# A change to a kernel

A Trainium2 kernel in Tile. Each change is traced through the code before it is run; then its result is given, and at the end why.

## The inputs

From the reference program:

~~~python
D_MODEL = 1024
BATCH = 1
SEQ = 2048
DEPTH = 1
D_INNER = 2 * D_MODEL
CONV_WIDTH = 4
EPS = 1e-6
LRU_WIDTH = D_INNER // 4
LRU_HEADS = 8
LRU_HEAD_DIM = LRU_WIDTH // LRU_HEADS
LRU_C = 8.0
HG_WIDTH = D_INNER // 4
HG_HEAD_DIM = 128
HG_HEADS = HG_WIDTH // HG_HEAD_DIM
HG_CHUNK = 64
SSD_WIDTH = D_INNER // 2
SSD_HEAD_DIM = 64
SSD_HEADS = SSD_WIDTH // SSD_HEAD_DIM
SSD_GROUPS = 2
SSD_STATE = 128
SSD_CHUNK = 128
SSD_CONV_DIM = SSD_WIDTH + 2 * SSD_GROUPS * SSD_STATE
SPLIT_SIZES = (LRU_WIDTH, LRU_WIDTH,
               HG_WIDTH, HG_WIDTH, HG_WIDTH, HG_WIDTH,
               SSD_WIDTH, SSD_CONV_DIM, SSD_HEADS)
N_IN = sum(SPLIT_SIZES)
kernel_name = "hybrid_rglru_hgrn2_ssd_parallel_heads"
_first_inputs = setup_inputs
_narrow_inputs = setup_inputs
~~~

The reference program's inputs, by name, type and shape:

~~~text
x: float32 [1, 2048, 1024]
c: float32 [1, 1024]
norm_w: float32 [1, 1024]
w_ada: float32 [1, 1024, 3072]
b_ada: float32 [1, 3072]
w_in: float32 [1, 1024, 5648]
lru_conv_w: float32 [1, 4, 512]
lru_conv_b: float32 [1, 512]
lru_wa: float32 [1, 8, 64, 64]
lru_ba: float32 [1, 8, 64]
lru_wx: float32 [1, 8, 64, 64]
lru_bx: float32 [1, 8, 64]
lru_lambda: float32 [1, 512]
hg_lb_logits: float32 [1, 512]
hg_norm_w: float32 [1, 512]
ssd_conv_w: float32 [1, 4, 1536]
ssd_conv_b: float32 [1, 1536]
ssd_dt_bias: float32 [1, 16]
ssd_a_log: float32 [1, 16]
ssd_d: float32 [1, 16]
ssd_norm_w: float32 [1, 1024]
w_out: float32 [1, 2048, 1024]
final_norm_w: float32 [1024]
~~~

## The kernel

This version passes the check below. Parts that the changes do not touch are left out, as marked.

~~~python
import itertools
from contextlib import ExitStack
import concourse.bass as bass
import concourse.tile as tile
from concourse import mybir
from concourse._compat import with_exitstack
F32 = mybir.dt.float32
F32R = mybir.dt.float32r
BF16 = mybir.dt.bfloat16
U8 = mybir.dt.uint8
AF = mybir.ActivationFunctionType
ALU = mybir.AluOpType
MUL, ADD, SUB, MAX, MIN = ALU.mult, ALU.add, ALU.subtract, ALU.max, ALU.min
PSUM = bass.MemoryType.PSUM
DRAM = bass.MemoryType.DRAM
P = 128
D = 1024
KT = D // P
T = 2048
TB = 512
NTB = T // TB
EPS = 1e-6
C_LX, C_LG, C_HQ, C_HF, C_HI, C_HG, C_SZ, C_SX, C_DT = (
    0, 512, 1024, 1536, 2048, 2560, 3072, 4096, 5632)
_COLS = {}
# ... lines 26 to 28 left out
                  ("hlb", 4), ("hnw", 4), ("scw", 48), ("scb", 12),
                  ("snw", 8), ("sd", 8)):
    _COLS[_name] = (_n, _w)
    _n += _w
NCOL = _n
NTMP = 32
NW = 8
PROG = ("X0 D0 w0 D1 D2 S0 U8 A0 Q0 U1 C0 D3 R0 W0 A1 U1 C1 H00 D4 A2 M00 C2 H01 w1 W1 D5 A3 M01 C3 H02 D6 A4 M02 C4 H03 X1 "
        "A5 M03 C5 H04 D7 A6 M04 C6 H05 S1 M05 H06 Q1 A7 R1 M06 C7 H10 H07 B K M10 H11 M11 H12 M07 H13 M12 H14 M13 "
        "H15 M14 H16 M15 H17 E M16 M17")
LW = 4
BW = (4, 1)
L0 = 0.01
@with_exitstack
def trunk(ctx, tc, x, x_t, w_mod, w_gate, w_in, w_out, wa, wx, cols, rows, ident_in,
          tri_in, masks_in, onehot_in, out):
    nc = tc.nc
    V, S, G, PE = nc.vector, nc.scalar, nc.gpsimd, nc.tensor
    cpool = ctx.enter_context(tc.tile_pool(name="cpool", bufs=1))
    dpool = ctx.enter_context(tc.tile_pool(name="dpool", bufs=1, space=DRAM))
    ps_mm = ctx.enter_context(tc.tile_pool(name="ps_mm", bufs=3, space=PSUM))
    ps_sc = ctx.enter_context(tc.tile_pool(name="ps_sc", bufs=2, space=PSUM))
    ps_oy = ctx.enter_context(tc.tile_pool(name="ps_oy", bufs=1, space=PSUM))
    ps_ms = ctx.enter_context(tc.tile_pool(name="ps_ms", bufs=2, space=PSUM))
    def bank(pool, tag, name, shape=(P, TB)):
        return pool.tile(list(shape), F32, tag=tag, name=name)
    def act(o, i, f, **kw):
        S.activation(o, i, f, **kw)
    def tt(e, o, a, b, op):
        e.tensor_tensor(o, a, b, op=op)
    def stt(o, a, s, b, op0, op1):
        V.scalar_tensor_tensor(o, a, s, b, op0=op0, op1=op1)
    ident = cpool.tile([P, P], F32, name="ident")
    nc.sync.dma_start(ident, ident_in)
    col = cpool.tile([P, NCOL], F32, name="col")
    nc.sync.dma_start(col, cols)
    def cc(name, i=0, n=1):
        s = _COLS[name][0]
        return col[:, s + i:s + i + n]
    ones = cpool.tile([P, P], F32, name="ones")
    V.memset(ones, 1.0)
    tri = cpool.tile([P, P], F32, name="tri")
    maskd = cpool.tile([P, 32], F32, name="maskd")
    masks = cpool.tile([P, 5, 32], U8, name="masks")
    rowp = cpool.tile([P, 32], F32, name="rowp")
    ohf = cpool.tile([P, 2, 8], F32, name="ohf")
    wab = cpool.tile([P, 2, 4, P], F32, name="wab")
    gsc = cpool.tile([P, 2, 8], F32, name="gsc")
    omlb = cpool.tile([P, 2, 4], F32, name="omlb")
    cpos = cpool.tile([P, 2, 4], F32, name="cpos")
    aneg = cpool.tile([P, 16], F32, name="aneg")
    cond = cpool.tile([P, 8], F32, name="cond")
    condz = cpool.tile([P, 8, 32], F32, name="condz")
    dhalf = cpool.tile([P, 8], F32, name="dhalf")
    halo = cpool.tile([P, 16, 3], F32, name="halo")
    lcar = cpool.tile([P, 4], F32, name="lcar")
    epsc = cpool.tile([P, 3], F32, name="epsc")
    ssq = cpool.tile([P, 3, 16], F32, name="ssq")
    rstd = cpool.tile([P, 3, 16], F32, name="rstd")
    yscr = [dpool.tile([4, P, 16, P], F32, name=f"yscr{i}") for i in range(NTB)]
    hp = ctx.enter_context(tc.tile_pool(name="hp", bufs=16))
    wp = ctx.enter_context(tc.tile_pool(name="wp", bufs=NW))
    tp = ctx.enter_context(tc.tile_pool(name="tp", bufs=2))
    ph1 = ExitStack()
    hpool = ph1.enter_context(tc.tile_pool(name="hpool", bufs=1))
    def tmp(name, shape=(P, TB), dt=F32, bufs=None):
        n = 1
        for d_ in shape[1:]:
            n *= d_
        if n * (2 if dt == BF16 else 4) >= 2048 and bufs is None:
            return tp.tile(list(shape), dt, tag="t", name=name, bufs=NTMP)
        kw = {} if bufs is None else {"bufs": bufs}
        return tp.tile(list(shape), dt, tag=name, name=name, **kw)
    def softplus(o, i, n, a_=None):
        e = tmp("sp_e", (P, n), bufs=1)
        w = tmp("sp_w", (P, n), bufs=1)
        z = tmp("sp_z", (P, n), bufs=1)
        p = tmp("sp_p", (P, n), bufs=1)
        stt(e, i, -1.0, i, MUL, MIN)
        (a_ or act)(e, e, AF.Exp)
        V.tensor_scalar(w, e, 2.0, None, op0=ADD)
        V.reciprocal(w, w)
# ... lines 111 to 113 left out
        V.tensor_scalar(p, w, ks[10], ks[9], op0=MUL, op1=ADD)
        for k in range(8, -1, -1):
            tt(V, p, p, w, MUL)
            V.tensor_scalar(p, p, ks[k], None, op0=ADD)
        stt(p, p, 2.0, z, MUL, MUL)
        stt(o, i, 0.0, p, MAX, ADD)
    def split(hi, lo, raw, eng=G, dep=None):
        after(S.activation(hi, raw, AF.Copy), None if eng is V else dep)
        after(eng.tensor_tensor(lo, raw, hi, op=SUB), dep if eng is V else None)
    NOSYNC = mybir.DependencyInfo(mybir.DependencyClass.NoSync, mybir.DependencyReason.DATA)
    def after(ins, name):
        if name is not None:
            tc.add_manual_dep(ins.ins, name, NOSYNC, reason="slot")
    last = [None]
    def sact(o, i, f, **kw):
        d_ = S.activation(o, i, f, **kw)
        after(d_, last[0])
        last[0] = d_.ins.name
    class Blocks:
        def __init__(self):
            self.todo, self.free, self.dep = [], NW, None
        def pump(self):
            while self.todo and self.todo[0].slots <= self.free:
                b = self.todo.pop(0)
                self.free -= b.slots
                b.load(self.dep)
        def retire(self, b, name):
            self.free += b.slots
            self.dep = name
            self.pump()
    blocks = Blocks()
    wts = {}
    class OBlock:
        slots = 2
        def __init__(self, k, pool=None, tag=None, dep=None):
            self.k, self.pool, self.tag = k, pool, tag
            if pool is wp:
                blocks.todo.append(self)
            else:
                self.load(dep)
        def load(self, dep):
            k, w = self.k, []
            for hl in range(2):
                if self.pool is not None:
                    t_ = self.pool.tile([P, D], F32R, tag=self.tag, name="wo")
                    w.append([t_[:, 0:TB], t_[:, TB:D]])
                else:
                    w.append([tmp("wo", (P, TB), F32R) for _ in range(2)])
            for nn in range(2):
                hi, lo = w[0][nn], w[1][nn]
                raw = tmp("rawo")
                d_ = nc.sync.dma_start(raw, w_out[k * P:(k + 1) * P, nn * TB:(nn + 1) * TB])
                after(d_, dep)
                if k >= 8:
                    act(hi, raw, AF.Copy, scale=cc("snw", k - 8))
# ... lines 169 to 172 left out
    class WBlock:
        slots = 2
        def __init__(self, c0, uses):
            self.c0, self.uses, self.raw = c0, uses, {}
            blocks.todo.append(self)
        def alloc(self):
            self.hl = [wp.tile([P, KT, P], F32R, tag="w", name="w") for _ in range(2)]
        def fetch(self, kh, dep=None):
            raw = self.raw[kh] = tmp("raw", (P, KT // 2, P))
            d_ = nc.sync.dma_start(raw, w_in[kh * 512:(kh + 1) * 512, self.c0:self.c0 + P]
                                   .rearrange("(k p) c -> p k c", p=P))
            after(d_, dep)
        def parts(self, kh, dep=None, e=G):
            ks = slice(4 * kh, 4 * kh + 4)
            split(self.hl[0][:, ks], self.hl[1][:, ks], self.raw[kh], e, dep)
        def load(self, dep):
            self.alloc()
            for kh in range(2):
                self.fetch(kh, dep)
                self.parts(kh)
        def used(self, name):
            self.uses -= 1
            if self.uses == 0:
                blocks.retire(self, name)
    class TBlock(WBlock):
        def alloc(self):
            self.hl = [Halves([None, None]), Halves([None, None])]
        def parts(self, kh, dep=None, e=G):
            hi, lo = [tmp("wt", (P, KT // 2, P), F32R) for _ in range(2)]
            self.hl[0].ts[kh], self.hl[1].ts[kh] = hi, lo
            split(hi, lo, self.raw[kh], e, dep)
        def used(self, name):
            pass
    class Halves:
        def __init__(self, ts):
            self.ts = ts
        def __getitem__(self, ix):
            return self.ts[ix[1] // 4][:, ix[1] % 4, :]
    class VBlock(WBlock):
        slots = 4
        def load(self, dep):
# ... lines 214 to 218 left out
            for kh in range(2):
                hi, lo = [wp.tile([P, KT // 2, 264], F32R, tag="w", name="vw") for _ in range(2)]
# ... lines 221 to 229 left out
    def load_x(tb, ts=None):
        r = []
        for k in range(KT):
            t_ = ts[k // 2][:, k % 2] if ts else tmp("xt")
            nc.sync.dma_start(t_, x_t[k * P:(k + 1) * P, tb * TB:(tb + 1) * TB])
            r.append(t_)
        return r
    def rsqrt_cols(st):
        sact(st, st, AF.Sqrt, scale=1.0 / D, bias=epsc[:, 0:1])
        V.reciprocal(st, st)
        return st
    def norm_stats(tb):
        st = tmp("xst", (P, 2, 4), bufs=2)
        for n in range(2):
            for i in range(4):
                r0 = tb * TB + i * P
                xr = tmp("xr")
                nc.sync.dma_start(xr, x[r0:r0 + P, n * TB:(n + 1) * TB])
                act(xr, xr, AF.Square, accum_out=st[:, n, i:i + 1])
        tt(V, st[:, 0], st[:, 0], st[:, 1], ADD)
        return st[:, 0]
    def norm_sum(xs, sqs):
        a = sqs[0][:, 0]
        for k in range(KT):
            sq = sqs[k // 2][:, k % 2]
            act(sq, xs[k], AF.Square)
            if k > 0:
                d_ = V.tensor_tensor(a, a, sq, op=ADD)
        return a, d_.ins.name
    def norm_cols(a):
        ps = bank(ps_ms, "ms", "ps_ss")
        for i in range(4):
            PE.matmul(ps[:, i:i + 1], a[:, i * P:(i + 1) * P], ones[:, 0:1], start=True, stop=True)
        st = tmp("xsc", (P, 4), bufs=2)
        sact(st, ps[:, 0:4], AF.Sqrt, scale=1.0 / D, bias=epsc[:, 0:1])
        V.reciprocal(st, st)
        return st
    def norm_rows(st):
        ps = bank(ps_ms, "ms", "ps_rb")
        for i in range(4):
            PE.matmul(ps[:, i * P:(i + 1) * P], st[:, i:i + 1].to_broadcast([P, P]), ident, start=True, stop=True)
        rb = tmp("rb")
        act(rb, ps, AF.Copy)
        return rb
    def h_pre(xs, rb, k):
        stt(xs[k], xs[k], gsc[:, 1, k:k + 1], rb, MUL, MUL)
    def h_tile(xs, k, dep=None):
        ht = hp.tile([P, 2, TB], F32R, tag="h", name="ht")
        d_ = S.activation(ht[:, 0], xs[k], AF.Identity, bias=gsc[:, 0, k:k + 1])
        after(d_, dep)
        stt(ht[:, 1], xs[k], gsc[:, 0, k:k + 1], ht[:, 0], ADD, SUB)
        return ht, d_.ins.name
    PASSES = ((0, 0), (0, 1), (1, 0))
    def proj_mm(ps, b, ht, k):
        for n, (wl, hl) in enumerate(PASSES):
            d_ = PE.matmul(ps, b.hl[wl][:, k, :], ht[:, hl, :], start=(k == 0 and n == 0),
                           stop=(k == KT - 1 and n == 2))
        return d_.ins.name
    def v_mm(ps, b, ht, k, c):
        for n, (hl, wl) in enumerate(PASSES):
            d_ = PE.matmul(ps[:, 0:264], ht[:, hl, c * P:(c + 1) * P], b.vw[k // 4][wl][:, k % 4, :],
                           start=(k == 0 and n == 0), stop=(k == KT - 1 and n == 2))
        return d_.ins.name
    h_use = {}
    def p_proj(b, hts, name, done):
        st = {}
        def piece(k):
            if k == 0:
                st["ps"] = bank(ps_mm, "mm", name)
            u = proj_mm(st["ps"], b, hts[k], k)
            h_use[id(hts[k])] = u
            if k == KT - 1:
                done(st["ps"])
                b.used(u)
        return [lambda k=k: piece(k) for k in range(KT)]
    def p_v(b, hts, v, dtr, p):
        st = {}
        def piece(c, k0):
            if k0 == 0:
                st["ps"] = bank(ps_mm, "mm", "ps_v")
            for k in (k0, k0 + 1):
                u = v_mm(st["ps"], b, hts[k], k, c)
            if k0 == KT - 2:
                v_out(st["ps"], v, dtr, p, c)
                b.used(u)
        return [lambda c=c, k=k: piece(c, k) for c in range(4) for k in range(0, KT, 2)]
    def v_out(ps, v, dtr, p, c):
        act(v[0][:, c], ps[:, 0:P], AF.Copy)
        act(v[1][:, c], ps[:, P:2 * P], AF.Copy)
        act(dtr[:, c, 8 * p:8 * p + 8], ps[:, 256:264], AF.Copy)
    def weave(pieces, branches):
        n = sum(c for _, c in branches)
# ... lines 322 to 335 left out
    VBL, WBL = [], []
# ... lines 337 to 340 left out
    for half in range(2):
        for p in range(2):
            if half == 0 and p == 0:
                WBL += [WBlock(C_HF, 2), WBlock(C_HQ, 2), TBlock(C_HG, 2)]
                blocks.todo.clear()
                blocks.free -= 4
            VBL.append(VBlock(p, 8))
            for h in (2 * p, 2 * p + 1):
                for c0 in (C_HF, C_HQ, C_HG):
                    if half == 1 or h > 0:
                        WBL.append(WBlock(c0 + h * P, 2))
        for g in range(2):
            for n in range(2):
                WBL.append(WBlock(C_SX + 1024 + 256 * n + g * P, 2))
            for j in range(4):
                WBL.append(WBlock(C_SX + (4 * g + j) * P, 2))
                WBL.append(WBlock(C_SZ + (4 * g + j) * P, 2))
        for i in range(4):
            WBL.append(WBlock(C_LX + i * P, 2))
            WBL.append(WBlock(C_LG + i * P, 2))
    for k in (4, 5, 10, 11):
        OBlock(k, wp, "w")
    mas, mws = {}, {}
    def mod_dma(j):
        mws[j] = []
        for q in range(4):
            wt = tmp("wta", (P, 2, 2 * P))
            nc.sync.dma_start(wt, w_mod[j, :, q * TB:(q + 1) * TB].rearrange("p (k c) -> p k c", k=2))
            mws[j].append(wt)
    def mod_mm(j):
        psm = bank(ps_ms, "ms", "psm")
        for k in range(KT):
            r = k % 4
            PE.matmul(psm[32 * r:32 * r + 32, 0:2 * P], condz[:, k, :], mws[j][k // 2][:, k % 2],
                      start=k < 4, stop=k >= 4)
        mas[j] = tmp("macc")
        act(mas[j][:, 0:2 * P], psm[:, 0:2 * P], AF.Copy)
    def mod_col(j):
        ma = mas.pop(j)
        psm = bank(ps_ms, "ms", "psm")
        for i in range(2):
            PE.matmul(psm[:, i:i + 1], ma[:, i * P:(i + 1) * P], ones[:, 0:1], start=True, stop=True)
        stt(gsc[:, 1, j:j + 1], psm[:, 1:2], 1.0, cc("b_scale", j), ADD, ADD)
        tt(V, gsc[:, 1, j:j + 1], gsc[:, 1, j:j + 1], cc("norm_w", j), MUL)
        tt(V, gsc[:, 0, j:j + 1], psm[:, 0:1], cc("b_shift", j), ADD)
    G.memset(wab, 0.0)
    G.memset(halo, 0.0)
    G.memset(lcar, 0.0)
    tc_pe = tc.manual_schedule(engines={mybir.EngineType.PE})
    tc_pe.__enter__()
    sel = hpool.tile([P, 2, 8], F32R, name="sel")
    def consts(dep):
        mf = tmp("mf", (P, 6, 32), bufs=1)
        for d_, s_ in ((mf, masks_in), (ohf, onehot_in), (tri, tri_in)):
            after(nc.sync.dma_start(d_, s_), dep)
        for gi, wsrc in ((0, wa), (1, wx)):
            for hh in range(2):
                after(nc.sync.dma_start(wab[hh * 64:(hh + 1) * 64, gi, :, hh * 64:(hh + 1) * 64],
                                        wsrc.rearrange("(t two) i j -> two i t j", two=2)[hh]), dep)
        after(nc.sync.dma_start(rowp, rows[0:1, 0:32].to_broadcast([P, 32])), dep)
        V.tensor_copy(maskd, mf[:, 0])
        V.tensor_copy(masks, mf[:, 1:6])
        V.tensor_copy(sel, ohf)
    def early():
        e4 = tmp("e4", (P, 4), bufs=1)
        p4 = tmp("p4", (P, 4), bufs=1)
        cs4 = tmp("cs4", (P, 4), bufs=1)
        tt(V, e4, cc("hlb", 0, 4), cc("hlb", 0, 4), MAX)
        tt(V, e4, cc("hlb", 0, 4), e4, SUB)
        sact(e4, e4, AF.Exp)
        V.reciprocal(p4, e4)
        tt(V, p4, e4, p4, MUL)
        V.tensor_copy(cs4, p4)
        tt(V, omlb[:, 0], cs4, p4, SUB)
        V.tensor_scalar(omlb[:, 1], omlb[:, 0], -1.0, 1.0, op0=MUL, op1=ADD)
        V.tensor_scalar(e4, cc("lam", 0, 4), -1.0, None, op0=MUL)
        softplus(cpos[:, 1], e4, 4, sact)
        V.tensor_scalar(cpos[:, 1], cpos[:, 1], 8.0, None, op0=MUL)
        V.tensor_scalar(cpos[:, 0], cpos[:, 1], -1.0, None, op0=MUL)
        V.tensor_scalar(dhalf, cc("sd", 0, 8), 0.5, None, op0=MUL)
# ... lines 421 to 424 left out
    for h in range(4):
        st = hpool.tile([P, P], F32, name=f"hst{h}")
        hst.append(st)
    for j in range(8):
        sst.append(hpool.tile([P, P], F32, name=f"sst{j}"))
    ssb = hpool.tile([P, 8, P], F32, name="ssb")
    G.memset(ssb, 0.0)
    def conv(ps, wi, wname, bname, i):
        raw = tmp("craw", (P, TB + 3))
        act(raw[:, 0:3], halo[:, wi, :], AF.Copy)
        act(raw[:, 3:], ps, AF.Copy)
        a = tmp("cacc")
        act(a, ps, AF.Identity, scale=cc(wname, 4 * i + 3), bias=cc(bname, i))
        act(halo[:, wi, :], ps[:, TB - 3:TB], AF.Copy)
        for k in range(3):
            stt(a, raw[:, k:k + TB], cc(wname, 4 * i + k), a, MUL, ADD)
        return a, raw[:, 0:TB]
    def put_y(tb, kt, y):
        nc.scalar.dma_start(yscr[tb][:, :, kt, :].rearrange("t p n -> p t n"),
                          y.rearrange("p (t n) -> p t n", n=P))
    def stats(acc, fam, tb):
        yield
        pq = bank(ps_ms, "ms", "pq")
        for i in range(4):
            PE.matmul(pq[:, i:i + 1], acc[:, i * P:(i + 1) * P], ones[:, 0:1], start=True, stop=True)
        act(ssq[:, fam, 4 * tb:4 * tb + 4], pq[:, 0:4], AF.Copy)
        yield
    evac = [None]
    def hg_f(ps_f, h):
        f = tmp("hg_f")
        K = tmp("hg_k")
        after(S.activation(f, ps_f, AF.Sigmoid), evac[0])
        act(K, ps_f, AF.Sigmoid, scale=-1.0)
        V.tensor_scalar(f, f, omlb[:, 1, h:h + 1], omlb[:, 0, h:h + 1], op0=MUL, op1=ADD)
        return f, K
    def hg_q(ps_q, f, h):
        QQ = tmp("hg_q", (P, 2, TB), bufs=4)
        q = QQ[:, 0]
        after(S.activation(q, ps_q, AF.Sigmoid), evac[0])
        stt(q, q, omlb[:, 1, h:h + 1], ps_q, MUL, MUL)
        tt(G, QQ[:, 1], q, f, MUL)
        return QQ
    def hg_g(ps_g, h):
        gs = tmp("hg_g")
        after(S.activation(gs, ps_g, AF.Sigmoid), evac[0])
        stt(gs, gs, cc("hnw", h), ps_g, MUL, MUL)
        return gs
    def hgrn(h, tbs, fq, vs, acc, first):
# ... lines 473 to 477 left out
        def blocks32(out, mv, rs=range(4), w=32, sh=0):
            for n in range(2):
                for c in range(4):
                    for r in rs:
                        o = c * P + 32 * r
                        PE.matmul(out(n, c, r), Ks[n][:, o:o + 32], mv[n][..., o + sh:o + sh + 32],
                                  start=True, stop=True)
        def at(bk, slot):
            return lambda n, c, r: bk[32 * r:32 * r + 32, slot, 4 * n + c]
        def pick(li, src):
            V.copy_predicated(sq, masks[:, li, :].unsqueeze(1).to_broadcast(B8), src)
        for li in range(7):
# ... lines 490 to 501 left out
            elif li == 3:
                b2 = bank(ps_sc, "sc", "ps_sB", (P, 2, 8, 32))
                blocks32(at(b2, 0), Qs)
                pick(1, b1[:, 0])
# ... lines 506 to 508 left out
            elif li == 5:
                b3 = bank(ps_sc, "sc", "ps_sB", (P, 2, 8, 32))
                blocks32(at(b3, 0), Qs, (0, 2), 32, 32)
                pick(3, b2[:, 0])
# ... lines 513 to 516 left out
                for r in (0, 2):
                    act(ssb[32 * r:32 * r + 32, :, 32 * r + 32:32 * r + 64], b3[32 * r:32 * r + 32, 0], AF.Copy)
            else:
                pC = bank(ps_ms, "ms", "ps_sC", (P, 8, 64))
                for n in range(2):
                    for c in range(4):
                        o = c * P
                        PE.matmul(pC[0:64, 4 * n + c], Ks[n][:, o:o + 64], Qs[n][:, o + 64:o + P],
                                  start=True, stop=True)
                act(ssb[0:64, :, 64:P], pC[0:64], AF.Copy)
            yield LW
            for n in range(2):
                Qv = Qs[n].rearrange("p (b two m) -> p b two m", two=2, m=m)
                Kv = Ks[n].rearrange("p (b two m) -> p b two m", two=2, m=m)
                Tv = Tm[n].rearrange("p (b two) -> p b two", two=2)
                tt(V, Qv[:, :, 1, :], Qv[:, :, 1, :], Tv[:, :, 0:1].to_broadcast([P, nb, m]), MUL)
                tt(V if li < 2 else G, Kv[:, :, 0, :], Kv[:, :, 0, :],
                   Tv[:, :, 1:2].to_broadcast([P, nb, m]), MUL)
                Tn = tmp(f"hg_t{li}", (P, nb), bufs=2)
                tt(V, Tn, Tv[:, :, 0], Tv[:, :, 1], MUL)
                Tm[n] = Tn
        kts = []
        for n in range(2):
            pk = bank(ps_ms, "ms", "ps_kt", (P, 4, P))
            for c in range(4):
                PE.transpose(pk[:, c], Ks[n][:, c * P:(c + 1) * P], ident)
            kt = tmp("hg_kt", (P, 4, P))
            act(kt, pk, AF.Copy)
            kts.append(kt)
        yield 2
        pkvs = []
        for n, tb in enumerate(tbs):
            pkv = bank(ps_ms, "ms", "ps_kv", (P, 4, P))
            for c in range(4):
                PE.matmul(pkv[:, c], kts[n][:, c], vs[tb][:, c], start=True, stop=True)
            pkvs.append(pkv)
        yield 2
        st = hst[h]
        for n, tb in enumerate(tbs):
            v, gs, f, pkv = vs[tb], GS[n], Fs[n], pkvs[n]
            po = bank(ps_oy, "oy", "ps_o", (P, 4, P))
            for c in range(4):
                ci = 4 * tb + c
                PE.matmul(po[:, c], v[:, c], ssb[:, 4 * n + c], start=True, stop=ci == 0)
                if ci == 0:
                    V.tensor_copy(st, pkv[:, c])
                else:
                    PE.matmul(po[:, c], st, Qs[n][:, c * P:(c + 1) * P], start=False, stop=True)
                    if ci < 4 * NTB - 1:
                        stt(st, st, Tm[n][:, c:c + 1], pkv[:, c], MUL, ADD)
                if c < 3:
                    yield
            pof = po.rearrange("p c n -> p (c n)")
            if not first:
                act(f, pof, AF.Square)
                tt(G, acc[tb], acc[tb], f, ADD)
            else:
                act(acc[tb], pof, AF.Square)
            tt(V, gs, pof, gs, MUL)
            put_y(tb, 4 + h, gs)
            yield
    HGW = 7 * LW + 12
    crs = {}
    def ssd_bc(g, tb, B2, C2, da, r):
        pt = bank(ps_ms, "ms", "ps_bt", (P, 4, P))
        for c in range(4):
            PE.transpose(pt[:, c], B2[:, c * P:(c + 1) * P], ident)
        bt = tmp("s_btok", (P, 4, P))
        act(bt, pt, AF.Copy)
        yield
        pg = bank(ps_ms, "ms", "ps_g", (P, 4, P))
        for c in range(4):
            PE.matmul(pg[:, c], B2[:, c * P:(c + 1) * P], C2[:, c * P:(c + 1) * P], start=True, stop=True)
        gm = tmp("s_gm", (P, 4, P))
        tt(V, gm, pg, tri.unsqueeze(1).to_broadcast([P, 4, P]), MUL)
        yield
        if g == 0:
            crs[tb] = ssd_cr(da)
        r[tb] = (bt, gm, C2, crs[tb])
        yield
    def ssd_dt(tb, dtr, r):
        xr = tmp("d_x", (P, 4, 16), bufs=1)
        tt(V, xr, dtr, rowp[:, 0:16].unsqueeze(1).to_broadcast([P, 4, 16]), ADD)
        dt = xr
        softplus(dt.rearrange("p c h -> p (c h)"), xr.rearrange("p c h -> p (c h)"), 64)
        da = tmp("d_a", (P, 4, 16))
        tt(V, da, dt, aneg.unsqueeze(1).to_broadcast([P, 4, 16]), MUL)
        dc = da
        pc = bank(ps_ms, "ms", "ps_cum", (P, 2, 64))
        PE.matmul(pc[:, 0], tri, dc.rearrange("p c h -> p (c h)"), start=True, stop=True)
        PE.matmul(pc[:, 1], ones, dc.rearrange("p c h -> p (c h)"), start=True, stop=True)
        d = tmp("d_all", (P, 4, 64))
        cum, dtp, ew, et = (d[:, i] for i in range(4))
        V.tensor_copy(cum, pc[:, 0])
        tt(V, ew, pc[:, 1], cum, SUB)
        act(ew, ew, AF.Exp)
        act(et, pc[:, 1], AF.Exp)
        V.tensor_scalar(dtp, dt.rearrange("p c h -> p (c h)"), 0.125, None, op0=MUL)
        r[tb] = (d, da)
        yield
    def ssd_cr(da):
        dag = tmp("d_g", (P, 4, P))
        G.memset(dag, 0.0)
        for n in range(4):
            V.tensor_copy(dag[:, :, 32 * n:32 * n + 8], da[:, :, 8 * (n // 2):8 * (n // 2) + 8])
        pr = bank(ps_ms, "ms", "ps_cr", (P, 4, P))
        for c in range(4):
            PE.matmul(pr[:, c], dag[:, c], tri, start=True, stop=True)
        cr = tmp("d_cr", (P, TB), F32R)
        prf = pr.rearrange("p c n -> p (c n)")
        V.tensor_copy(cr, prf)
        for o in (32, 96):
            tt(V, cr[o:o + 8], prf[o:o + 8], cr[o:o + 8], SUB)
        return cr
    def ssd_x(i, ps_x):
        a, t = conv(ps_x, 4 + i, "scw", "scb", i)
        act(t, a, AF.Tanh, scale=0.5)
        stt(a, t, 1.0, a, ADD, MUL)
        return a
    def ssd_a(g, j, tb, x2, bcg, d, r):
        bt, gm, C2, cr = bcg[tb]
        i = 4 * g + j
        h0 = 2 * i
        cum, dtp, ew = (d[:, n].rearrange("p (c h) -> p c h", h=16) for n in range(3))
        px = bank(ps_ms, "ms", "ps_xtr", (P, 4, 2, 64))
        pxf = px.rearrange("p c h n -> p c (h n)")
        for c in range(4):
            PE.transpose(pxf[:, c], x2[:, c * P:(c + 1) * P], ident)
        Ms, Cs = [], []
        xdt = tmp("s_xdt", (P, 4, 2, 64))
        tt(V, xdt, px, dtp[:, :, h0:h0 + 2].unsqueeze(3).to_broadcast([P, 4, 2, 64]), MUL)
        xw = tmp("s_xw", (P, 4, 2, 64))
        tt(G, xw, xdt, ew[:, :, h0:h0 + 2].unsqueeze(3).to_broadcast([P, 4, 2, 64]), MUL)
        for hh in range(2):
            pb = bank(ps_sc, "sc", "ps_bcr", (P, 4, P))
            PE.matmul(pb.rearrange("p c n -> p (c n)"), sel[:, g, 2 * j + hh:2 * j + hh + 1].to_broadcast([P, P]), cr,
                      start=True, stop=True)
            m = tmp("s_m", (P, 4, P))
            for c in range(4):
                V.tensor_scalar(m[:, c], pb[:, c], cum[:, c, h0 + hh:h0 + hh + 1], 0.0, op0=SUB, op1=MIN)
            ce = tmp("s_ce")
            act(ce, pb.rearrange("p c n -> p (c n)"), AF.Exp)
            act(m, m, AF.Exp)
            tt(V, m, m, gm, MUL)
            tt(G, ce, ce, C2, MUL)
            Ms.append(m)
            Cs.append(ce)
            r[tb] = (xdt, xw, Ms, Cs)
            yield
    def ssd_b(g, j, tbs, xz, bcg, dts, acc, r):
        i = 4 * g + j
        h0 = 2 * i
        sv, prev = {}, None if tbs[0] == 0 else sst[i]
        for tb in tbs:
            bt, xw = bcg[tb][0], r[tb][1]
            et = dts[tb][0][:, 3].rearrange("p (c h) -> p c h", h=16)
            pkv = bank(ps_ms, "ms", "ps_bx", (P, 4, 2, 64))
            for c in range(4):
                PE.matmul(pkv[:, c].rearrange("p h n -> p (h n)"), bt[:, c],
                          xw[:, c].rearrange("p h n -> p (h n)"), start=True, stop=True)
            new = tmp("s_st", (P, 4, P))
            sv[tb] = [prev] + [new[:, c] for c in range(3)]
            for c in range(4):
                ci = 4 * tb + c
                if ci == 4 * NTB - 1:
                    break
                nx = sst[i] if ci == 2 * NTB - 1 else new[:, c]
                if ci == 0:
                    V.tensor_copy(nx, pkv[:, c].rearrange("p h n -> p (h n)"))
                    continue
                for hh in range(2):
                    hs = slice(64 * hh, 64 * hh + 64)
                    stt(nx[:, hs], sv[tb][c][:, hs], et[:, c, h0 + hh:h0 + hh + 1], pkv[:, c, hh], MUL, ADD)
            prev = new[:, 3]
            yield BW[0]
        pys = {}
        for n, tb in enumerate(tbs):
            xdt, xw, Ms, Cs = r[tb]
            pool, tag = ((ps_oy, "oy"), (ps_ms, "ms"))[n]
            py = pys[tb] = bank(pool, tag, "ps_y", (P, 4, P))
            for c in range(4):
                for hh in range(2):
                    PE.matmul(py[64 * hh:64 * hh + 64, c], xdt[:, c, hh], Ms[hh][:, c], start=True,
                              stop=sv[tb][c] is None)
                for hh in range(2):
                    if sv[tb][c] is None:
                        break
                    PE.matmul(py[64 * hh:64 * hh + 64, c], sv[tb][c][:, 64 * hh:64 * hh + 64],
                              Cs[hh][:, c * P:(c + 1) * P], start=False, stop=True)
        for tb in tbs:
            x2, z, py = xz[0, tb], xz[1, tb], pys[tb]
            y = x2
            stt(y, x2, dhalf[:, i:i + 1], py.rearrange("p c n -> p (c n)"), MUL, ADD)
            tt(G, y, y, z, MUL)
            if j == 0:
                act(acc[tb], y, AF.Square)
            else:
                act(z, y, AF.Square)
                tt(G, acc[tb], acc[tb], z, ADD)
            put_y(tb, 8 + i, y)
        yield 2 * BW[1]
    def ssd_z(ps_z):
        z = tmp("s_z")
        act(z, ps_z, AF.Tanh, scale=0.5)
        stt(z, z, 1.0, ps_z, ADD, MUL)
        return z
    def lru_g(ps_g):
        gs = tmp("l_gs")
        sact(gs, ps_g, AF.Sigmoid)
        tt(V, gs, gs, ps_g, MUL)
        return gs
    def lru(i, tbs, xa, gs, l0=L0):
        r, ig = {}, {}
        for n, tb in enumerate(tbs):
            pool, tag = ((ps_sc, "sc"), (ps_ms, "ms"))[n if l0 < 1 else 0]
            pr, pi = bank(pool, tag, "ps_r"), bank(pool, tag, "ps_i")
            PE.matmul(pr, wab[:, 0, i, :], xa[tb][0], start=True, stop=True)
            PE.matmul(pi, wab[:, 1, i, :], xa[tb][0], start=True, stop=True)
            r[tb] = tmp("l_r")
            sact(r[tb], pr, AF.Sigmoid, bias=cc("lba", i))
            ig[tb] = tmp("l_i")
            sact(ig[tb], pi, AF.Sigmoid, bias=cc("lbx", i))
# ... lines 739 to 742 left out
        for tb in tbs:
# ... lines 744 to 750 left out
        for tb in tbs:
            sact(xa[tb][1], xa[tb][1], AF.Sqrt)
        for tb in tbs:
# ... lines 754 to 761 left out
    def gate_calc(n):
        gt = tmp("gate")
        gate.append(gt)
        for k in range(KT):
            wt = tmp("wtg")
            nc.sync.dma_start(wt, w_gate[k * P:(k + 1) * P, n * TB:(n + 1) * TB])
            if k == 0:
                V.tensor_scalar(gt, wt, cond[:, 0:1], None, op0=MUL)
            else:
                stt(gt, wt, cond[:, k:k + 1], gt, MUL, ADD)
            if k % 2 == 1:
                yield
    def gate_rows():
        for n in range(2):
            br = tmp("br")
            nc.sync.dma_start(br, rows[0:1, 32 + D + n * TB:32 + D + (n + 1) * TB].to_broadcast([P, TB]))
            pg = bank(ps_sc, "sc", "ps_gate")
            PE.matmul(pg, ones, gate[n], start=True, stop=True)
            tt(V, gate[n], pg, br, ADD)
        yield
    def norm_gen(xs, st):
        rb = norm_rows(rsqrt_cols(st))
        yield
        for k in range(KT):
            h_pre(xs, rb, k)
            if k % 4 == 3:
                yield
    def some(g, n):
        for w_ in itertools.islice(g, n):
            yield w_
    def gap():
        yield
    def h_build(tb, xs, hts, dep):
        for k in range(KT):
            hts[k] = h_tile(xs, k, dep[k] if dep else None)[0]
            yield
    NG = 3
# ... lines 799 to 803 left out
    FAMS = (1, 2, 3, 0)
    units = [(gi, f) for gi in range(len(groups)) for f in FAMS]
    yys, oos = {}, {}
    def fetch(u, lo=G):
        gi, fam = units[u]
        for t in groups[gi]:
            yr = tmp("yr", (P, 4, P))
            nc.sync.dma_start(yr, yscr[t // 4][t % 4, :, 4 * fam:4 * fam + 4, :])
            yy = [tmp("yy", (P, 4, P), F32R) for _ in range(2)]
            act(yy[0], yr, AF.Copy)
            tt(lo, yy[1], yr, yy[0], SUB)
            yys[u, t] = yy
    HTS = {}
    vit, wit = iter(VBL), iter(WBL)
    pend = []
    def run(pieces, branches=()):
        weave(pieces, list(branches))
    xs_next, xst = None, {}
    for half in range(2):
        tbs = (2 * half, 2 * half + 1)
        dtr = {tb: tmp("dtr", (P, 4, 16)) for tb in tbs}
        acc = {tb: tmp("acc") for tb in tbs}
        dts = {}
        for p in range(2):
# ... lines 828 to 831 left out
            def d_f(h, tb):
                return lambda ps: fq.__setitem__((h, tb), hg_f(ps, h))
            def d_q(h, tb):
                return lambda ps: fq.__setitem__((h, tb), fq[h, tb] + (hg_q(ps, fq[h, tb][0], h),))
            def d_g(h, tb):
                return lambda ps: fq.__setitem__((h, tb), fq[h, tb] + (hg_g(ps, h),))
            def pv(tb):
                return p_v(vb, HTS[tb], vs[tb], dtr[tb], p)
            def pf(w, h, tb):
                return p_proj(w, HTS[tb], "ps_f", d_f(h, tb))
            def pq_(w, h, tb):
                return p_proj(w, HTS[tb], "ps_q", d_q(h, tb))
            def pg(w, h, tb):
                return p_proj(w, HTS[tb], "ps_g", d_g(h, tb))
            h = 2 * p
            if half == 0 and p == 0:
# ... lines 848 to 853 left out
                sqs = [[hp.tile([P, 2, TB], F32, tag="h", name="xsq") for _ in range(4)] for _ in tbs]
                x0s = [wp.tile([P, 2, TB], F32, tag="w", name="xt") for _ in range(4)]
                for op_ in PROG.split():
# ... lines 857 to 884 left out
                    elif o_ == "U":
                        pu = bank(ps_ms, "ms", "warm", (P, 4, P))
                        for _ in range(ar[0]):
                            PE.matmul(pu, ones, ones.unsqueeze(1).to_broadcast([P, 4, P]), start=True, stop=True)
                    elif o_ == "K":
                        consts(u_)
# ... lines 891 to 905 left out
            else:
                if p == 0:
                    g_ = pend[0][0]
                    run(pv(tbs[0]) + pf(wf, h, tbs[0]) + pq_(wq, h, tbs[0]),
                        [(some(g_, 1), L0), (norm_gen(xs_next, xst[1]), 3),
                         (h_build(tbs[1], xs_next, HTS[tbs[1]], hdep[tbs[1]]), 8), (some(g_, 9), 3)] + pend[1:])
                    run(pv(tbs[1]) + pf(wf, h, tbs[1]) + pq_(wq, h, tbs[1]) + pg(wg, h, tbs[0]) + pg(wg, h, tbs[1]))
                else:
                    ps_ = pv(tbs[0]) + pv(tbs[1])
                    for w, f in ((wf, pf), (wq, pq_), (wg, pg)):
                        for tb in tbs:
                            ps_ += f(w, h, tb)
                    run(ps_, pend)
            if half == 1 or p == 1:
                first = []
            pend = [(hgrn(h, tbs, {tb: fq[h, tb] for tb in tbs}, {tb: vs[tb][0] for tb in tbs}, acc, h == 0), HGW)]
            h += 1
            ps_ = first
            for f in (pf, pq_, pg):
                w = next(wit)
                for tb in tbs:
                    ps_ += f(w, h, tb)
            run(ps_, pend)
            pend = [(hgrn(h, tbs, {tb: fq[h, tb] for tb in tbs}, {tb: vs[tb][1] for tb in tbs}, acc, False), HGW)]
        if half == 0:
            act(aneg, rowp[:, 16:32], AF.Exp)
            V.tensor_scalar(aneg, aneg, -1.0, None, op0=MUL)
        dt_ = [(ssd_dt(tb, dtr[tb], dts), 1) for tb in tbs]
        st_ = [(stats(acc[tb], 0, tb), 2) for tb in tbs]
        pend = dt_ + pend + st_
        late = []
        for g in range(2):
            bc, bcg, ps_ = {}, {}, []
            for n in range(2):
                w = next(wit)
                for tb in tbs:
                    ps_ += p_proj(w, HTS[tb], "ps_bc",
                                  lambda ps, n=n, tb=tb: bc.__setitem__((n, tb), ssd_x(8 + 2 * n + g, ps)))
            run(ps_, pend)
            pend = [(ssd_bc(g, tb, bc[0, tb], bc[1, tb], dts[tb][1], bcg), 3) for tb in tbs] + late
            late = []
            acc = {tb: tmp("acc") for tb in tbs}
            for j in range(4):
                if half == 0 and g == 1 and j in (1, 2):
                    xst[j - 1] = norm_stats(1 + j)
                xz, ps_ = {}, []
                w = next(wit)
                for tb in tbs:
                    ps_ += p_proj(w, HTS[tb], "ps_x",
                                  lambda ps, tb=tb, xz=xz, i=4 * g + j: xz.__setitem__((0, tb), ssd_x(i, ps)))
                w = next(wit)
                for tb in tbs:
                    ps_ += p_proj(w, HTS[tb], "ps_z", lambda ps, tb=tb, xz=xz: xz.__setitem__((1, tb), ssd_z(ps)))
                run(ps_, pend)
                sr = {}
                pend = [(ssd_a(g, j, tb, xz[0, tb], bcg, dts[tb][0], sr), 2) for tb in tbs]
                pend += [(gap(), 1)]
                pend += [(ssd_b(g, j, tbs, xz, bcg, dts, acc, sr), 2 * BW[0] + 2 * BW[1])]
            late = [(stats(acc[tb], 1 + g, tb), 2) for tb in tbs]
        hdep = {}
        for i in range(4):
            xa, gs = {}, {}
            wx_, wg = next(wit), next(wit)
            def px(tb):
                return p_proj(wx_, HTS[tb], "ps_lx", lambda ps: xa.__setitem__(tb, conv(ps, i, "lcw", "lcb", i)))
            def pgl(tb):
                return p_proj(wg, HTS[tb], "ps_lg", lambda ps: gs.__setitem__(tb, lru_g(ps)))
            if i == 2 and half == 0:
                xs_ = load_x(2)
                pend += [(norm_gen(xs_, xst[0]), 3)]
            if i in (1, 2) and half == 1:
                pend += [(gate_calc(i - 1), 4)]
            if i < 3:
                run(px(tbs[0]) + px(tbs[1]) + pgl(tbs[0]) + pgl(tbs[1]), pend)
            else:
                run(px(tbs[0]) + pgl(tbs[0]), pend)
                hb = []
                if half == 0:
# ... lines 984 to 993 left out
            l0 = 5 if i == 3 and half == 1 else 2 if i == 2 and half == 0 else L0
            pend = [(lru(i, tbs, xa, gs, l0), 3 + l0)] + late
            late = []
    ph1.close()
    act(rstd[:, 0, :], ssq[:, 0, :], AF.Sqrt, scale=1.0 / 512, bias=epsc[:, 0:1])
    act(rstd[:, 1:3, :], ssq[:, 1:3, :], AF.Sqrt, scale=1.0 / 512, bias=epsc[:, 1:2])
    V.reciprocal(rstd, rstd)
    fw = [tmp("fw") for _ in range(2)]
    for n in range(2):
        nc.sync.dma_start(fw[n], rows[0:1, 32 + n * TB:32 + (n + 1) * TB].to_broadcast([P, TB]))
    op = ctx.enter_context(tc.tile_pool(name="op", bufs=2))
    def unit(u):
# ... lines 1006 to 1009 left out
        def mm(k4, t, n):
# ... lines 1011 to 1023 left out
            if fam == 1:
                act(on, ps, AF.Copy, scale=rstd[:, 0, t:t + 1])
            elif fam == 0:
                tt(V, on, ps, on, ADD)
            else:
                stt(on, ps, rstd[:, fam - 1, t:t + 1], on, MUL, ADD)
        if len(grp) > 1:
            r = [lambda k4=k4, t=t, n=n: mm(k4, t, n) for k4 in range(4) for t in grp for n in range(2)]
# ... lines 1032 to 1034 left out
    def finish(t):
        ss = tmp("ss", (P, 2))
        for n in range(2):
            xr = tmp("xr")
            nc.sync.dma_start(xr, x[t * P:(t + 1) * P, n * TB:(n + 1) * TB])
            o = oos[t][n]
            tt(V, o, o, gate[n], MUL)
            tt(V, o, o, xr, ADD)
            act(xr, o, AF.Square, accum_out=ss[:, n:n + 1])
        tt(V, ss[:, 0:1], ss[:, 0:1], ss[:, 1:2], ADD)
        act(ss[:, 0:1], ss[:, 0:1], AF.Sqrt, scale=1.0 / D, bias=epsc[:, 0:1])
        V.reciprocal(ss[:, 0:1], ss[:, 0:1])
        for n in range(2):
            o = oos[t][n]
            stt(o, o, ss[:, 0:1], fw[n], MUL, MUL)
            nc.gpsimd.dma_start(out[t * P:(t + 1) * P, n * TB:(n + 1) * TB], o)
    CUTS = ((0, 0, TB), (1, 0, TB // 2), (1, TB // 2, TB // 2))
    def last_unit(u):
# ... lines 1053 to 1055 left out
        for n in range(2):
            xr = tmp("xr")
            nc.sync.dma_start(xr, x[t * P:(t + 1) * P, n * TB:(n + 1) * TB])
            tt(G, oos[t][n], oos[t][n], gate[n], MUL)
            tt(G, oos[t][n], oos[t][n], xr, ADD)
        def mm(ci, k4):
# ... lines 1062 to 1081 left out
            else:
                act(ss[:, 2:3], ss[:, 2:3], AF.Sqrt, scale=1.0 / D, bias=ss[:, 3:4])
                V.reciprocal(ss[:, 2:3], ss[:, 2:3])
                act(of, of, AF.Copy, scale=ss[:, 2:3])
                stt(oos[t][1], oos[t][1], ss[:, 2:3], fw[1], MUL, MUL)
                nc.scalar.dma_start(out[t * P:(t + 1) * P, 0:TB], of)
                nc.sync.dma_start(out[t * P:(t + 1) * P, TB:D], oos[t][1])
        return [lambda ci=ci, k4=k4: mm(ci, k4) for ci in range(3) for k4 in range(4)]
    for u in range(len(units)):
# ... lines 1091 to 1093 left out
        if u == 0:
            weave(pcs, pend)
            for k in (12, 13, 14, 15):
                OBlock(k, hp, "h", h_use[id(HTS[3][2 * (k - 12) + 1])])
            OBlock(0, op, "wo")
        elif u == 1:
            weave(pcs, [(gate_rows(), 1)])
            OBlock(1)
            OBlock(2)
            OBlock(3)
        else:
            for f in pcs:
                f()
        if units[u][1] == FAMS[-1] and u + 1 < len(units):
            for t in groups[units[u][0]]:
                finish(t)
    tc_pe.__exit__(None, None, None)
_INS = ["x", "x_t", "w_mod", "w_gate", "w_in", "w_out", "wa", "wx", "cols", "rows", "ident", "tri", "masks", "onehot"]
def _arrays(inp):
    import numpy as np
    g = {k: np.asarray(v) for k, v in inp.items()}
    def colmaj(v):
        return np.ascontiguousarray(v.reshape(-1, P).T)
    def taps(w):
        k, n = w.shape
        return w.reshape(k, n // P, P).transpose(2, 1, 0).reshape(P, -1)
    b = g["b_ada"][0]
    parts = dict(norm_w=colmaj(g["norm_w"][0]), b_shift=colmaj(b[0:D]), b_scale=colmaj(b[D:2 * D]),
                 c=colmaj(g["c"][0]), lcw=taps(g["lru_conv_w"][0]), lcb=colmaj(g["lru_conv_b"][0]),
                 lba=colmaj(g["lru_ba"][0].reshape(-1)), lbx=colmaj(g["lru_bx"][0].reshape(-1)),
                 lam=colmaj(g["lru_lambda"][0]), hlb=colmaj(g["hg_lb_logits"][0]),
                 hnw=colmaj(g["hg_norm_w"][0]), scw=taps(g["ssd_conv_w"][0]),
                 scb=colmaj(g["ssd_conv_b"][0]), snw=colmaj(g["ssd_norm_w"][0]),
                 sd=colmaj(np.repeat(g["ssd_d"][0], 64)))
    cols = np.concatenate([parts[n] for n in _COLS], axis=1)
    rows = np.concatenate([g["ssd_dt_bias"][0], g["ssd_a_log"][0], g["final_norm_w"], b[2 * D:]])[None]
    i = np.arange(P)
    masks = np.zeros((P, 6, 32), np.float32)
    s_, t_ = (i % 32)[:, None], np.arange(32)[None, :]
    masks[:, 0, :] = s_ == t_
    for li in range(5):
        m = 1 << li
        masks[:, li + 1, :] = ((t_ // m) % 2 == 1) & (s_ // m == t_ // m - 1)
    onehot = np.zeros((P, 2, 8), np.float32)
    for n in range(4):
        onehot[32 * n + np.arange(8), n // 2, np.arange(8)] = 1.0
    wada = g["w_ada"][0]
    w_mod = wada[:, :2 * D].reshape(8, P, 2, 8, P).transpose(3, 1, 0, 2, 4).reshape(8, P, 2048)
    r = dict(x=g["x"][0], x_t=g["x"][0].T, w_mod=w_mod, w_gate=wada[:, 2 * D:], w_in=g["w_in"][0], w_out=g["w_out"][0],
             wa=g["lru_wa"][0], wx=g["lru_wx"][0], cols=cols, rows=rows,
             ident=np.eye(P, dtype=np.float32),
             tri=(i[:, None] <= i[None, :]).astype(np.float32), masks=masks, onehot=onehot)
    return {k: np.ascontiguousarray(v) for k, v in r.items()}
def build(arrays):
    import concourse.bacc as bacc
    nc = bacc.Bacc("TRN2", target_bir_lowering=False, num_devices=1)
    args = [nc.dram_tensor(f"in_{n}", arrays[n].shape, mybir.dt.from_np(arrays[n].dtype),
                           kind="ExternalInput").ap() for n in _INS]
    out = nc.dram_tensor("out_0", (T, D), F32, kind="ExternalOutput").ap()
    with tile.TileContext(nc, schedule_with_timeline_sim=True) as tc:
        trunk(tc, *args, out)
    return nc
def kernel(**inputs):
    from concourse.bass_utils import run_bass_kernel_spmd
    arrays = _arrays(inputs)
    nc = build(arrays)
    r = run_bass_kernel_spmd(nc, [{f"in_{n}": arrays[n] for n in _INS}], core_ids=[0])
    return r.results[0]["out_0"].reshape(1, T, D)
~~~

## The check

Each version is built for the chip and then run in the instruction-level simulator with its race detector on. The run must end, and the outputs must be finite and agree with the reference within bounds. A version can fail by a data race, a semaphore race, a deadlock, NaN or inf, wrong values, a read of memory that it has not written, or a refusal by the build. The simulator fills memory that was never written with NaN and refuses most reads of bytes that still belong to an earlier tile. Tile gives a tile its slot at its first write; tiles of one tag take their slots in the order in which the code first writes them, while other ready work may be reordered; a deadlock over slots is found when the kernel is built. The race detector takes semaphore waits and drains, with what follows from them, as order. Queue order serves between TensorE's matmuls and transposes, except in the row-tile case below; on another engine it does not order a compute instruction's write after an earlier compute instruction's read, whatever the distance. It also counts as data races, when nothing orders them, two engines on one PSUM bank and 32-partition quadrant, reads included; two matmuls from different row tiles of one tiling mode into one bank and quadrant; and two Pool instructions in which different Q7 cores both read or both write the same 16 partitions, the cores being counted from each operand's start partition. A wait on an engine's compute instruction covers its earlier compute instructions. Most reads of SBUF or PSUM bytes last written under another tensor's name are refused, padding included.

## Change 1, to the kernel above

~~~diff
--- before.py
+++ after.py
@@ -41,7 +41,7 @@
 L0 = 0.01
 @with_exitstack
 def trunk(ctx, tc, x, x_t, w_mod, w_gate, w_in, w_out, wa, wx, cols, rows, ident_in,
-          tri_in, masks_in, onehot_in, out):
+          tri_in, masks_in, out):
     nc = tc.nc
     V, S, G, PE = nc.vector, nc.scalar, nc.gpsimd, nc.tensor
     cpool = ctx.enter_context(tc.tile_pool(name="cpool", bufs=1))
@@ -71,7 +71,6 @@
     maskd = cpool.tile([P, 32], F32, name="maskd")
     masks = cpool.tile([P, 5, 32], U8, name="masks")
     rowp = cpool.tile([P, 32], F32, name="rowp")
-    ohf = cpool.tile([P, 2, 8], F32, name="ohf")
     wab = cpool.tile([P, 2, 4, P], F32, name="wab")
     gsc = cpool.tile([P, 2, 8], F32, name="gsc")
     omlb = cpool.tile([P, 2, 4], F32, name="omlb")
@@ -85,6 +84,7 @@
     epsc = cpool.tile([P, 3], F32, name="epsc")
     ssq = cpool.tile([P, 3, 16], F32, name="ssq")
     rstd = cpool.tile([P, 3, 16], F32, name="rstd")
+    crd = [dpool.tile([16, TB], F32, name=f"crd{i}") for i in range(NTB)]
     yscr = [dpool.tile([4, P, 16, P], F32, name=f"yscr{i}") for i in range(NTB)]
     hp = ctx.enter_context(tc.tile_pool(name="hp", bufs=16))
     wp = ctx.enter_context(tc.tile_pool(name="wp", bufs=NW))
@@ -388,10 +388,9 @@
     G.memset(lcar, 0.0)
     tc_pe = tc.manual_schedule(engines={mybir.EngineType.PE})
     tc_pe.__enter__()
-    sel = hpool.tile([P, 2, 8], F32R, name="sel")
     def consts(dep):
         mf = tmp("mf", (P, 6, 32), bufs=1)
-        for d_, s_ in ((mf, masks_in), (ohf, onehot_in), (tri, tri_in)):
+        for d_, s_ in ((mf, masks_in), (tri, tri_in)):
             after(nc.sync.dma_start(d_, s_), dep)
         for gi, wsrc in ((0, wa), (1, wx)):
             for hh in range(2):
@@ -400,7 +399,6 @@
         after(nc.sync.dma_start(rowp, rows[0:1, 0:32].to_broadcast([P, 32])), dep)
         V.tensor_copy(maskd, mf[:, 0])
         V.tensor_copy(masks, mf[:, 1:6])
-        V.tensor_copy(sel, ohf)
     def early():
         e4 = tmp("e4", (P, 4), bufs=1)
         p4 = tmp("p4", (P, 4), bufs=1)
@@ -576,7 +574,6 @@
             put_y(tb, 4 + h, gs)
             yield
     HGW = 7 * LW + 12
-    crs = {}
     def ssd_bc(g, tb, B2, C2, da, r):
         pt = bank(ps_ms, "ms", "ps_bt", (P, 4, P))
         for c in range(4):
@@ -591,8 +588,8 @@
         tt(V, gm, pg, tri.unsqueeze(1).to_broadcast([P, 4, P]), MUL)
         yield
         if g == 0:
-            crs[tb] = ssd_cr(da)
-        r[tb] = (bt, gm, C2, crs[tb])
+            ssd_cr(tb, da)
+        r[tb] = (bt, gm, C2)
         yield
     def ssd_dt(tb, dtr, r):
         xr = tmp("d_x", (P, 4, 16), bufs=1)
@@ -614,27 +611,31 @@
         V.tensor_scalar(dtp, dt.rearrange("p c h -> p (c h)"), 0.125, None, op0=MUL)
         r[tb] = (d, da)
         yield
-    def ssd_cr(da):
+    def ssd_cr(tb, da):
         dag = tmp("d_g", (P, 4, P))
         G.memset(dag, 0.0)
-        for n in range(4):
-            V.tensor_copy(dag[:, :, 32 * n:32 * n + 8], da[:, :, 8 * (n // 2):8 * (n // 2) + 8])
+        V.tensor_copy(dag[:, :, 0:16], da)
         pr = bank(ps_ms, "ms", "ps_cr", (P, 4, P))
         for c in range(4):
             PE.matmul(pr[:, c], dag[:, c], tri, start=True, stop=True)
-        cr = tmp("d_cr", (P, TB), F32R)
-        prf = pr.rearrange("p c n -> p (c n)")
-        V.tensor_copy(cr, prf)
-        for o in (32, 96):
-            tt(V, cr[o:o + 8], prf[o:o + 8], cr[o:o + 8], SUB)
-        return cr
+        cr = tmp("d_cr")
+        act(cr[0:16], pr.rearrange("p c n -> p (c n)")[0:16], AF.Copy)
+        nc.sync.dma_start(crd[tb], cr[0:16])
+    def ssd_cb(i, tb):
+        r = []
+        for hh in range(2):
+            cb = tmp("s_cb")
+            h_ = 2 * i + hh
+            nc.sync.dma_start(cb, crd[tb][h_:h_ + 1, :].to_broadcast([P, TB]))
+            r.append(cb)
+        return r
     def ssd_x(i, ps_x):
         a, t = conv(ps_x, 4 + i, "scw", "scb", i)
         act(t, a, AF.Tanh, scale=0.5)
         stt(a, t, 1.0, a, ADD, MUL)
         return a
-    def ssd_a(g, j, tb, x2, bcg, d, r):
-        bt, gm, C2, cr = bcg[tb]
+    def ssd_a(g, j, tb, x2, bcg, d, cbs, r):
+        bt, gm, C2 = bcg[tb]
         i = 4 * g + j
         h0 = 2 * i
         cum, dtp, ew = (d[:, n].rearrange("p (c h) -> p c h", h=16) for n in range(3))
@@ -648,15 +649,12 @@
         xw = tmp("s_xw", (P, 4, 2, 64))
         tt(G, xw, xdt, ew[:, :, h0:h0 + 2].unsqueeze(3).to_broadcast([P, 4, 2, 64]), MUL)
         for hh in range(2):
-            pb = bank(ps_sc, "sc", "ps_bcr", (P, 4, P))
-            PE.matmul(pb.rearrange("p c n -> p (c n)"), sel[:, g, 2 * j + hh:2 * j + hh + 1].to_broadcast([P, P]), cr,
-                      start=True, stop=True)
-            m = tmp("s_m", (P, 4, P))
+            m = cbs[tb][hh].rearrange("p (c n) -> p c n", n=P)
+            ce = tmp("s_ce")
+            act(ce, cbs[tb][hh], AF.Exp)
             for c in range(4):
-                V.tensor_scalar(m[:, c], pb[:, c], cum[:, c, h0 + hh:h0 + hh + 1], 0.0, op0=SUB, op1=MIN)
-            ce = tmp("s_ce")
-            act(ce, pb.rearrange("p c n -> p (c n)"), AF.Exp)
-            act(m, m, AF.Exp)
+                act(m[:, c], m[:, c], AF.Relu, scale=-1.0, bias=cum[:, c, h0 + hh:h0 + hh + 1])
+            act(m, m, AF.Exp, scale=-1.0)
             tt(V, m, m, gm, MUL)
             tt(G, ce, ce, C2, MUL)
             Ms.append(m)
@@ -958,7 +956,8 @@
                     ps_ += p_proj(w, HTS[tb], "ps_z", lambda ps, tb=tb, xz=xz: xz.__setitem__((1, tb), ssd_z(ps)))
                 run(ps_, pend)
                 sr = {}
-                pend = [(ssd_a(g, j, tb, xz[0, tb], bcg, dts[tb][0], sr), 2) for tb in tbs]
+                cbs = {tb: ssd_cb(4 * g + j, tb) for tb in tbs}
+                pend = [(ssd_a(g, j, tb, xz[0, tb], bcg, dts[tb][0], cbs, sr), 2) for tb in tbs]
                 pend += [(gap(), 1)]
                 pend += [(ssd_b(g, j, tbs, xz, bcg, dts, acc, sr), 2 * BW[0] + 2 * BW[1])]
             late = [(stats(acc[tb], 1 + g, tb), 2) for tb in tbs]
@@ -1108,7 +1107,7 @@
             for t in groups[units[u][0]]:
                 finish(t)
     tc_pe.__exit__(None, None, None)
-_INS = ["x", "x_t", "w_mod", "w_gate", "w_in", "w_out", "wa", "wx", "cols", "rows", "ident", "tri", "masks", "onehot"]
+_INS = ["x", "x_t", "w_mod", "w_gate", "w_in", "w_out", "wa", "wx", "cols", "rows", "ident", "tri", "masks"]
 def _arrays(inp):
     import numpy as np
     g = {k: np.asarray(v) for k, v in inp.items()}
@@ -1134,15 +1133,12 @@
     for li in range(5):
         m = 1 << li
         masks[:, li + 1, :] = ((t_ // m) % 2 == 1) & (s_ // m == t_ // m - 1)
-    onehot = np.zeros((P, 2, 8), np.float32)
-    for n in range(4):
-        onehot[32 * n + np.arange(8), n // 2, np.arange(8)] = 1.0
     wada = g["w_ada"][0]
     w_mod = wada[:, :2 * D].reshape(8, P, 2, 8, P).transpose(3, 1, 0, 2, 4).reshape(8, P, 2048)
     r = dict(x=g["x"][0], x_t=g["x"][0].T, w_mod=w_mod, w_gate=wada[:, 2 * D:], w_in=g["w_in"][0], w_out=g["w_out"][0],
              wa=g["lru_wa"][0], wx=g["lru_wx"][0], cols=cols, rows=rows,
              ident=np.eye(P, dtype=np.float32),
-             tri=(i[:, None] <= i[None, :]).astype(np.float32), masks=masks, onehot=onehot)
+             tri=(i[:, None] <= i[None, :]).astype(np.float32), masks=masks)
     return {k: np.ascontiguousarray(v) for k, v in r.items()}
 def build(arrays):
     import concourse.bacc as bacc
~~~

### Trace

1. The diff, in order.
 - `trunk` loses the argument `onehot_in`.
 - `ohf`, 64 bytes per partition in `cpool`, goes.
 - `crd` arrives: four DRAM tiles of [16, 512] F32, named crd0 to crd3, in `dpool`.
 - `sel`, 64 bytes in `hpool`, goes, with the DMA into `ohf` and the copy from `ohf` to `sel` in `consts`.
 - `crs` goes, and `ssd_bc` calls `ssd_cr(tb, da)` and stores a triple.
 - `ssd_cr` copies `da` into 16 columns, runs the same four matmuls into one `ms` bank, evacuates 16 rows on ScalarE to `d_cr` (tag "t"), and stores them to `crd[tb]`.
 - `ssd_cb` is new: two [P, 512] tiles `s_cb` (tag "t") per call, loaded by a broadcast from DRAM.
 - `ssd_a` takes `cbs`; the `sc` bank, its matmul and `s_m` go; ScalarE Relu and Exp work in place.
 - The caller makes `cbs` after `run`.
 - `_INS` and `_arrays` lose "onehot".

2. Do the arguments still line up? `_INS` now ends "rows", "ident", "tri", "masks"; `trunk` ends `rows, ident_in, tri_in, masks_in, out`. `build` passes `*args, out`, so 13 inputs meet 13 names. The printed users of `ohf`, `sel` and `crs` are all removed. The left-out parts of the kernel cannot be searched for them.

3. Does `ssd_cr` give the right rows? `da` is [P, 4, 16], and `V.tensor_copy(dag[:, :, 0:16], da)` fills columns 0 to 15 of each chunk after `G.memset(dag, 0.0)` has zeroed all 128. The matmul gives out[m, n] = sum over k of dag[k, c, m] * tri[k, n], with tri 1 for k <= n. Row m is therefore the running sum of head m in chunk c, for m = 0 to 15. Rows 16 to 127 are zeros that nothing reads. Each matmul writes 128 columns, and four fill one 2 KiB bank; all bits are started per matmul and nothing accumulates.
 `act(cr[0:16], pr.rearrange("p c n -> p (c n)")[0:16], AF.Copy)` reads PSUM from partition 0 and writes SBUF, both legal for ScalarE. `cr` is read only at `cr[0:16]`, exactly the written part. The DMA moves [16, 512] to a DRAM tile of that shape. The old lo rows at 32 and 96 existed for the F32R matmul that is gone.

4. Who writes `crd` before `ssd_cb` reads it? For g = 0, j = 0, `pend` holds the `ssd_bc` generators when `run(ps_, pend)` is called, and `cbs = {tb: ssd_cb(4 * g + j, tb) for tb in tbs}` comes after it. Would a branch be left undrained? `weave` is partly left out. `pend` is overwritten directly after, so an undrained branch would never issue its remaining work, and `bcg[tb]` could be missing in the next run's `ssd_a`. The printed structure needs every branch finished by the return.
 Half 0 writes crd0 and crd1, half 1 crd2 and crd3, each once, under `if g == 0`. For g = 1 the reads find the same rows, as the reused `crs[tb]` did. Row index: `h_ = 2 * i + hh`, with i from 0 to 7, gives 0 to 15; first trip rows 0 and 1, a middle trip i = 4 rows 8 and 9, last 14 and 15. All are in bounds.

5. Is the store ordered before the load? Both go out on `nc.sync`. The Trainium skill states that two DMAs on one engine are not ordered for read-after-write and that the reader must wait for the first one's completion semaphore. Here `crd` is a `dpool` tile, so the framework tracks the write and the read of it and emits that wait; `yscr`, stored by `nc.scalar` and loaded by `nc.sync`, takes the same route. No raw DRAM pointer bypasses the tracking, so the race suspicion ends here.
 The broadcast repeats the source, not the destination: `crd[tb][h_:h_ + 1, :].to_broadcast([P, TB])` has the form of the `rows[0:1, ...]` loads, and each of the 128 by 512 destination elements is named once.

6. Is the arithmetic of `ssd_a` the same? Before: m = min(pb - cum, 0), then exp(m). Now ScalarE computes func(scale * in + bias), so Relu gives max(cum - cr, 0), and Exp with scale -1 gives exp(min(cr - cum, 0)). These are equal. `cum[:, c, h0 + hh:h0 + hh + 1]` is a [P, 1] F32 operand indexed by token partition, as before. The broadcast row holds the target-token sum on every partition, which is what the one-hot matmul built. `m` views the tile as "p (c n)" with n = 128, matching the (c n) order that `ssd_cr` stored.

7. Does the in-place write spoil `ce`? `act(ce, cbs[tb][hh], AF.Exp)` comes before the four Relu calls that overwrite the same bytes. Both are on ScalarE, where queue order alone does not place a write after an earlier read for the detector. They are traced as a write after a read on one tile, so a wait is generated. Each Relu covers one chunk at equal input and output addresses; the Exp then covers all four. `tt(V, m, m, gm, MUL)` follows on VectorE, and `Ms` feeds the F32 matmul with the view as earlier with the tile.
 NaN or overflow: `cr` is a negative running sum, exp is at most 1, and the Relu result is nonnegative. The DMA has written all 128 partitions.

8. Can the early `s_cb` tiles exhaust tag "t" (32 slots)? Each takes 512 * 4 = 2048 bytes, so `tmp` puts it there. Count against the old code after k of the four (tb, hh) heads: old, two `d_cr` plus k `s_m` plus k `s_ce` = 2 + 2k; new, four `s_cb` plus k `s_ce` = 4 + k. That is 2 against 4 at k = 0, 4 against 5 at k = 1, 6 against 6 at k = 2, and 10 against 8 at k = 4.
 The extra two exist only at the start of a run. There the printed live set is `xz` 4, `bt`, `gm`, `C2` for two blocks 6, `acc` 2 and `s_cb` 4, which is 16, plus short-lived weight `raw` tiles. Near the end, xdt and xw add 4 and the four `s_ce` 4, but the old code carried two more there.

9. Can code-order allocation itself close a cycle? At g = 0, j = 0 the first `s_cb` write waits for the `crd` store, which needs `d_g`, `d_cr` and the `ms` bank, all first written earlier in code. The later "t" tiles, including `raw` weights, queue behind `s_cb`, but nothing that `s_cb` needs comes after it. The TensorE order is the code order, and its `ps_cr` matmuls are already issued. `norm_stats` before j = 1 and 2 of half 0 adds `xr` tiles one at a time on top of the 16. `load_x(2)` with 8 tiles comes at i = 2 of the LRU loop, after the last `ssd_b`, whose matmuls read `Ms`, has been woven into the i = 0 run, so the `s_cb` tiles are gone. No cycle appears.

10. What went with the removed blocks? The `sc` banks lose a user, so `hgrn` and `lru` meet less pressure. No PSUM bank has a new pair of concurrent users: `ps_cr` is now read by ScalarE after the matmuls, through the tracked tile. SBUF shrinks by 128 bytes per partition. `d_all` is still held by `dts` for the half, and `cum` is now read by ScalarE instead of VectorE; both reads are tracked.

11. Weighing: no printed line gives a race, an unwritten read or a wrong index. The riskiest new access is the broadcast load of `crd[tb]`, which `run(ps_, pend)` before `cbs = ...` and the tracked `dpool` tile put after the store. The remaining doubt is slot pressure at run starts, where the count grows by two well below the peak. The forecast is a pass.

Verdict before the run: it passes the check (chance of passing: 88 in 100).

### Result

The version passed the check. It also gave the right result on a Trainium2 chip.

## Why change 1 passed

A near version produced NaN or inf:

~~~text
NonfiniteError: dt.float32@s_cb_3669_set:[[512, 128], [1, 128]]_acted has 7196 nonfinite elements, 43.9208984375%
~~~

From that version to this one:

~~~diff
--- before.py
+++ after.py
@@ -605,6 +605,6 @@
         d = tmp("d_all", (P, 4, 64))
         cum, dtp, ew, et = (d[:, i] for i in range(4))
-        V.tensor_scalar(cum, pc[:, 0], -1.0, None, op0=MUL)
-        tt(V, ew, pc[:, 1], cum, ADD)
+        V.tensor_copy(cum, pc[:, 0])
+        tt(V, ew, pc[:, 1], cum, SUB)
         act(ew, ew, AF.Exp)
         act(et, pc[:, 1], AF.Exp)
@@ -654,6 +654,7 @@
             act(ce, cbs[tb][hh], AF.Exp)
             for c in range(4):
-                act(m[:, c], m[:, c], AF.Exp, bias=cum[:, c, h0 + hh:h0 + hh + 1])
-            stt(m, m, 1.0, gm, MIN, MUL)
+                act(m[:, c], m[:, c], AF.Relu, scale=-1.0, bias=cum[:, c, h0 + hh:h0 + hh + 1])
+            act(m, m, AF.Exp, scale=-1.0)
+            tt(V, m, m, gm, MUL)
             tt(G, ce, ce, C2, MUL)
             Ms.append(m)
~~~

The easiest place to break was the masked half of each 128 by 128 block in `ssd_a`. There the target token comes before the source token. The running sum of `da` falls, because `aneg` is negative and `dt` comes out of `softplus`. So `cr - cum` is positive there, and its bare exponential can overflow.

The near version did that: `act(m[:, c], m[:, c], AF.Exp, bias=cum[...])`, with `cum` negated, and only then `stt(m, m, 1.0, gm, MIN, MUL)`. The message names an `s_cb` tile as `_acted`, with 7196 nonfinite elements at 43.92 percent. That is 7196 of 16384, one chunk, and below the 8128 masked pairs. The deciding rule is the check's: no inf on the way, even where `MIN` and the zeros of `gm` would have removed it.

This version clamps first. With `cum` copied without the change of sign, `AF.Relu` with `scale=-1.0` gives max(cum - cr, 0). Then `act(m, m, AF.Exp, scale=-1.0)` sees only nonpositive arguments, so masked pairs become 1 and `gm` makes them 0. `ce` is the exponential of a nonpositive sum.

The `crd` store and its broadcast load are ordered through the `dpool` tile, which the clean race detector agrees with.

The trace in hindsight. The forecast was right. Steps 6 and 7 decided it: max(cum - cr, 0) equals the old minimum with its sign turned, and "exp is at most 1" closes overflow. The trace did not say that the clamp must stand before the exponential, which is the point the near run shows.

Step 9 is false in "`xr` tiles one at a time": `norm_stats` makes eight `xr` tiles per call, and no line makes one wait for another's release, so several can be live. The slot conclusion still held, as the build found no deadlock.

Step 4 rested on the left-out `weave` draining its branches, and step 8 on a partial count of tag "t". The pass settles both for this version, and the race doubt of step 5 for the simulator.

To carry over. When a masked decay exp(a - b) is moved to another engine, check that the clamp comes before the exponential, since a later minimum or zero mask does not keep inf out of the intermediate that the check inspects.
